# A change to a kernel

A Trainium2 kernel in raw Bass. Each change is traced through the code before it is run; then its result is given, and at the end why.

## The inputs

From the reference program:

~~~python
D_MODEL = 1024
BATCH = 1
SEQ = 256
DEPTH = 2
DEC_BATCH = 8
DEC_SEQ = 8
PAST_LEN = 256
PAGE_SIZE = 128
N_EVEN = (DEPTH + 1) // 2
N_ODD = DEPTH // 2
A_HEADS = 8
A_KV_HEADS = 2
A_HEAD_DIM = D_MODEL // 16
A_WIDTH = A_HEADS * A_HEAD_DIM
ROT_DIM = A_HEAD_DIM // 4
ROPE_THETA = 500000.0
IDX_HEADS = 4
IDX_DIM = A_HEAD_DIM
TOPK_MAX = 256
Q_BLOCK = 128
RET_HEADS = 4
RET_HEAD_DIM = D_MODEL // 8
RET_WIDTH = RET_HEADS * RET_HEAD_DIM
RET_THETA = 10000.0
RET_CHUNK = 128
D_RNN = D_MODEL
RG_BLOCKS = 8
RG_BLOCK_W = D_RNN // RG_BLOCKS
CONV_W = 4
RG_C = 8.0
D_FF = 128 * ((8 * D_MODEL // 3 + 127) // 128)
EPS = 1e-6
N_MOD = 9
EVEN_SIZES = (A_WIDTH, A_KV_HEADS * A_HEAD_DIM, A_KV_HEADS * A_HEAD_DIM, IDX_HEADS * IDX_DIM, IDX_HEADS, IDX_DIM,
              RET_WIDTH, RET_WIDTH, RET_WIDTH, RET_WIDTH)
P_EVEN = sum(EVEN_SIZES)
kernel_name = 'hybrid_dsa_retention_rglru_step'
~~~

The reference program's inputs, by name, type and shape:

~~~text
x_prompt: float32 [1, 256, 1024]
x_sample: float32 [8, 8, 1024]
cache_k: float32 [1, 20, 128, 2, 64]
cache_v: float32 [1, 20, 128, 2, 64]
cache_kidx: float32 [1, 20, 128, 64]
state_ret: float32 [1, 8, 4, 128, 128]
state_conv: float32 [1, 8, 3, 1024]
state_rglru: float32 [1, 8, 1024]
page_table: int32 [8, 2]
c_prompt: float32 [1, 1024]
c_sample: float32 [8, 1024]
w_ada: float32 [2, 1024, 9216]
b_ada: float32 [2, 9216]
g_pre: float32 [2, 3, 1024]
g_post: float32 [2, 3, 1024]
w_ffn_gate: float32 [2, 2, 1024, 2816]
w_ffn_up: float32 [2, 2, 1024, 2816]
w_ffn_down: float32 [2, 2, 2816, 1024]
w_in_even: float32 [1, 1024, 3140]
w_out_even: float32 [1, 1024, 1024]
w_in_odd: float32 [1, 1024, 2048]
w_out_odd: float32 [1, 1024, 1024]
conv_w: float32 [1, 4, 1024]
conv_b: float32 [1, 1024]
w_rg_a: float32 [1, 8, 128, 128]
b_rg_a: float32 [1, 1024]
w_rg_x: float32 [1, 8, 128, 128]
b_rg_x: float32 [1, 1024]
rg_lambda: float32 [1, 1024]
~~~

## The kernel

This version passes the check below. Parts that the changes do not touch are left out, as marked.

~~~python
from contextlib import ExitStack
import numpy as np
import concourse.bass as bass
from concourse import mybir
P = 128
F32 = mybir.dt.float32
F32R = mybir.dt.float32r
I32 = mybir.dt.int32
ALU = mybir.AluOpType
ACT = mybir.ActivationFunctionType
AX = mybir.AxisListType.X
D = 1024
KC = D // P
PTOK = 256
NB, NT = 8, 8
STOK = NB * NT
TOK = PTOK + STOK
NCOND = 1 + NB
FF = 2816
FC = FF // P
HFC = FC // 2
# ... lines 22 to 28 stand in the diff
PAGE = 128
N_PHYS = 20
HD = 64
NH, NKV = 8, 2
NR = NH // NKV
# ... lines 34 to 47 left out
B_V, B_WI = 8, 9
# ... lines 49 to 69 stand in the diff
        self.eng, self.sem, self.n = eng, sem, 0
    def did(self, ins):
        ins.then_inc(self.sem, 1)
        self.n += 1
        return self.n
    def wait(self, at=None):
        self.eng.wait_ge(self.sem, self.n if at is None else at)
# ... lines 77 to 84 left out
def row(ap3, i):
    if isinstance(i, int):
        return ap3[i]
    return ap3[bass.ds(i, 1), :, :].rearrange("o p n -> p (o n)")
def build(nc, t):
    with ExitStack() as ctx:
        sems = {}
        def sem(name):
            if name not in sems:
                sems[name] = ctx.enter_context(nc.semaphore(name))
            return sems[name]
        def sb(name, shape, dt=F32):
            return ctx.enter_context(nc.sbuf_tensor(name, shape, dt))
# ... lines 98 to 115 left out
        w_raw = sb("w_raw", [P, 2, 2048])
        w_hi = [sb(f"w_hi{s}", [P, 2048], F32R) for s in range(2)]
        w_lo = [sb(f"w_lo{s}", [P, 2048], F32R) for s in range(2)]
# ... lines 119 to 121 left out
        relu = rb("relu", [P, 2, 4 * P])
# ... lines 123 to 134 stand in the diff
        rstd = sb("rstd", [P, TOK])
        rms = sb("rms", [P, TOK])
        eps = sb("eps", [P, 1])
        sqacc = sb("sqacc", [P, TOK])
# ... lines 139 to 150 stand in the diff
        B_ADA, B_MOD, B_STAT = (4, 7), 5, 6
        def phase():
            stack = ExitStack()
            return stack, lambda name, shape, dt=F32: stack.enter_context(nc.sbuf_tensor(name, shape, dt))
        stack, pb = phase()
        mid_hi = pb("mid_hi", [P, FC, TOK], F32R)
        mid_lo = pb("mid_lo", [P, FC, TOK], F32R)
# ... lines 158 to 209 left out
        w_landed = [[sem(f"w_landed{s}{h}") for h in range(2)] for s in range(2)]
# ... lines 211 to 220 stand in the diff
        sil_ready = sem("sil_ready")
        gu_free = sem("gu_free")
        mid_high = sem("mid_high")
# ... lines 224 to 226 left out
        y_evac = sem("y_evac")
# ... lines 228 to 231 left out
        xmod_ready = sem("xmod_ready")
# ... lines 233 to 239 stand in the diff
        dve_step = sem("dve_step")
        act_step = sem("act_step")
        SUB = {"down0": 0, "even_out": 1, "down1": 2, "down2": 3, "odd_out": 4, "down3": 5}
        PREP = {"gate0": 0, "even_in": 1, "even_out": 2, "gate1": 3, "gate2": 4, "odd_in": 5,
                "odd_out": 6, "gate3": 7}
        PNORM = {"gate0": 0, "even_in": 1, "gate1": 2, "gate2": 3, "odd_in": 4, "gate3": 5}
        def scale_at(sub, k):
            return CH_L * (sub // 3) + (3 * (sub % 3) + 1) * KC + k
        def shift_at(sub, k):
            return CH_L * (sub // 3) + (3 * (sub % 3)) * KC + k
        def gate_at(sub, k):
# ... lines 251 to 266 stand in the diff
            return ap2.rearrange("p (b t) -> p b t", b=NB)
        p_evac = sem("p_evac")
        rope_mm = sem("rope_mm")
        rope_done = sem("rope_done")
        perm_in, rope_in = sem("perm_in"), sem("rope_in")
        even_in_dma = sem("even_in_dma")
        PB = 4
# ... lines 274 to 293 left out
        pt_done, pt_ready, pv_done, pv_out = sem("pt_done"), sem("pt_ready"), sem("pv_done"), sem("pv_out")
# ... lines 295 to 299 left out
        UNITS = [("p", qt, j) for qt in range(2) for j in range(NR)] + [("s", bh, 0) for bh in range(2)]
        N_PU = 2 * NR
        def unit_keys(u):
            kind, a, _ = UNITS[u]
# ... lines 304 to 307 left out
        def logit_banks(u):
            nk = unit_keys(u)
            if UNITS[u][0] == "p":
# ... lines 311 to 316 stand in the diff
            for dst, src in ((bias_p[:, :, :], t["bias_p"]), (bias_s[:, :], t["bias_s"]),
# ... lines 318 to 321 left out
                gp.dma_start(dst, src).then_inc(even_in_dma, 16)
            gp.dma_start(ones_h[:, :], t["ones_h"]).then_inc(perm_in, 16)
            gp.wait_ge(xn_ready, 8 * (PREP["even_in"] + 1))
# ... lines 325 to 349 left out
        def pe_even(pe, three_passes, w_half, both_blocks):
# ... lines 351 to 391 left out
            def after(b):
# ... lines 393 to 414 left out
                elif b == 19:
                    pe.wait_ge(weighed, 1)
                    for bh in range(2):
# ... lines 418 to 424 stand in the diff
                if b > 1:
# ... lines 426 to 866 left out
        xc_ready = sem("xc_ready")
        conv_ready = sem("conv_ready")
# ... lines 869 to 885 left out
            def tile(c):
                s, j = (base + c) % 2, c % 2
                pe.wait_ge(xc_ready, CR + c - 1)
                if c == 0:
                    both_blocks("odd_in", s, (0, 1), True).then_inc(w_used, 1)
                    return
                for h in range(2):
                    w_half(base + c, h)
                    for k in range(KC):
                        last = three_passes(ps[:, 2 * j + h, 0:TOK], s, (h * KC + k) * P, xn_hi[:, k, :],
                                            xn_lo[:, k, :], k == 0, k == KC - 1)
                    last.then_inc(half_used if h == 0 else w_used, 1)
# ... lines 898 to 1032 left out
        block = ctx.enter_context(nc.Block())
        @block.sync
        def _(sp_):
            def load_w(src, tile, n, width=2048):
                s = slot(n)
                for h, cols in enumerate(halves(width)):
# ... lines 1039 to 1109 stand in the diff
                        at_slot((W_BASE[stage] + j) % 2)
                        load_w(t["pj"], first_tile + 2 * i + j, W_BASE[stage] + 2 * i + j)
# ... lines 1112 to 1129 left out
        def _(pe):
            def three_passes(out, s, w_at, xhi, xlo, start, stop):
                hi = w_hi[s][:, w_at:w_at + P]
                pe.matmul(out, hi, xhi, start=start, stop=False)
                pe.matmul(out, hi, xlo, start=False, stop=False)
                return pe.matmul(out, w_lo[s][:, w_at:w_at + P], xhi, start=False, stop=stop)
            def w_half(n, h):
                pe.wait_ge(w_split, CR + 2 * n + h + 1)
            def both_blocks(stage, s, banks, signal_half=False):
                w_half(W_BASE[stage], 0)
                w_half(W_BASE[stage], 1)
                for k in range(KC):
                    pe.wait_ge(xn_ready, 8 * PREP[stage] + k + 1)
                    for b in range(2):
                        last = three_passes(ps[:, banks[b], 0:TOK], s, (b * KC + k) * P, xn_hi[:, k, :],
                                            xn_lo[:, k, :], k == 0, k == KC - 1)
# ... lines 1146 to 1175 stand in the diff
                    pe.wait_ge(sqx_ready, 8 * s + k + 1)
                    last = pe.matmul(ps[:, B_STAT, 0:TOK], ones_d[:, :], sqx[:, k, :],
                                     start=(k == 0), stop=(k == KC - 1))
                last.then_inc(stat_done, 1)
            def stat_y(stage):
                pe.wait_ge(y_evac, CR + 8 * (SUB[stage] + 1))
                pe.matmul(ps[:, B_STAT, 0:TOK], ones_d[:, :], sqacc[:, :], start=True, stop=True)\
                  .then_inc(stat_done, 1)
            def gate_up(ff):
                stage = f"gate{ff}"
# ... lines 1186 to 1193 stand in the diff
                        else:
                            for b in range(2):
                                w_half(n, b)
                                for k in range(KC):
# ... lines 1198 to 1230 stand in the diff
                        s = (W_BASE[stage] + j) % 2
                        if first and j == 0:
                            pe.wait_ge(y_evac, CR + 8 * SUB[stage])
                            both_blocks(stage, s, (0, 1), True).then_inc(w_used, 1)
                            continue
                        for b in range(2):
                            w_half(W_BASE[stage] + 2 * i + j, b)
                            q = 8 * SUB[stage] + 4 * i + 2 * j + b
                            pe.wait_ge(y_evac, CR + q - 1)
                            for k in range(KC):
                                last = three_passes(ps[:, b, 0:TOK], s, (b * KC + k) * P, xn_hi[:, k, :],
                                                    xn_lo[:, k, :], k == 0, k == KC - 1)
                            last.then_inc(half_used if b == 0 else w_used, 1)
# ... lines 1244 to 1258 stand in the diff
            down(0)
            stat_y("down0")
# ... lines 1261 to 1281 left out
        def _(act):
            def split_w(n, s, width=2048):
                act.wait_ge(w_used, CR + n - 1)
                for h, cols in enumerate(halves(width)):
                    act.wait_ge(w_landed[s][h], 16 * (half_of(n) + 1))
                    act.activation(w_hi[s][:, cols], w_raw[:, s, cols], ACT.Copy).then_inc(w_high, 1)
# ... lines 1288 to 1307 stand in the diff
                act.wait_ge(stat_done, s)
                act.activation(rms[:, :], ps[:, B_STAT, 0:TOK], ACT.Sqrt, bias=eps[:, 0:1]).then_inc(rms_ready, 1)
# ... lines 1310 to 1315 left out
            def modulate(prep):
                sub = PNORM[prep]
                act.wait_ge(coef_ready, 2 * sub + 1)
                for k in range(KC):
                    act.wait_ge(xr_ready, 8 * sub + k + 1)
                    steps.did(act.activation(f[:, k, 0:PTOK], f[:, k, 0:PTOK], ACT.Identity,
                                             scale=modT[:, scale_at(sub, k), 0:1],
                                             bias=modT[:, shift_at(sub, k), 0:1]))
                    steps.wait()
                    act.wait_ge(xmod_ready, 8 * sub + k + 1)
                    act.activation(xn_hi[:, k, :], f[:, k, :], ACT.Copy).then_inc(xn_high, 1)
            def gate_up(ff):
                stage = f"gate{ff}"
                def body(i, first=False):
                    for j in range(2):
                        n, p = W_BASE[stage] + 2 * i + j, FC * ff + 2 * i + j
# ... lines 1332 to 1348 stand in the diff
                               scale=gate_of(stage, m)[:, 0:1])
                act.activation(sq2[:, b, :], ps[:, b, 0:TOK], ACT.Square).then_inc(sq_ready, 1)
            def gate_of(stage, m):
                return at(modT, gate_at(SUB[stage], 0) + m)
# ... lines 1353 to 1359 stand in the diff
                            if not (last and ff == N_FFN - 1 and j == 3):
# ... lines 1361 to 1370 stand in the diff
            def out_projection(stage, done):
                act.wait_ge(coef_ready, 2 * SUB[stage] + 2)
                with act.Fori(0, 2) as i:
                    for j in range(2):
# ... lines 1375 to 1377 left out
                        leave(stage, 8 * SUB[stage] + 4 * i + 2 * j, 0, 4 * i + 2 * j)
# ... lines 1379 to 1403 stand in the diff
            gate_up(0)
# ... lines 1405 to 1408 left out
            root(3)
# ... lines 1410 to 1416 stand in the diff
            root(5)
# ... lines 1418 to 1444 left out
        def _(dve):
            def split_w(n, s, width=2048):
                for h, cols in enumerate(halves(width)):
# ... lines 1448 to 1483 stand in the diff
                dve.wait_ge(rms_ready, s)
                dve.reciprocal(rstd[:, :], rms[:, :]).then_inc(rstd_ready, 1)
                dve.wait_ge(rstd_ready, s)
            def add_residual(stage):
                def add(k):
                    steps.wait(marks[k])
                    dve.tensor_tensor(x[:, k, :], x[:, k, :], f[:, k, :], ALU.add).then_inc(x_ready, 1)
# ... lines 1491 to 1515 left out
            def gate_up(ff):
                stage = f"gate{ff}"
                def body(i, first=False):
                    for j in range(2):
# ... lines 1520 to 1527 stand in the diff
                           .then_inc(gu_free, 1)
# ... lines 1529 to 1539 stand in the diff
                                  per_sample(at(modT, gate_at(SUB[stage], 0) + m)[:, 1:NCOND]), ALU.mult)
                dve.wait_ge(y_evac, CR + q)
                dve.tensor_tensor(sqacc[:, :], sqacc[:, :], sq2[:, b, :], ALU.add).then_inc(y_evac, 1)
            def start_sum():
                steps.did(dve.memset(sqacc[:, :], 0.0))
                steps.wait()
            def down(ff):
# ... lines 1547 to 1565 stand in the diff
                start_sum()
                with dve.Fori(0, 2) as i:
                    for j in range(2):
# ... lines 1569 to 1571 left out
                        dve.wait_ge(w_used, CR + W_BASE[stage] + 2 * i + j + 1)
                        leave(stage, 8 * SUB[stage] + 4 * i + 2 * j + 1, 1, 4 * i + 2 * j + 1)
            def softplus_start():
                z, w = sp[0], sp[2]
                dve.wait_ge(lam_in, 16)
                steps.did(dve.tensor_scalar(w[:, :], lam[:, :], -1.0, None, ALU.mult))
                steps.wait()
                dve.tensor_tensor(z[:, :], w[:, :], lam[:, :], ALU.max).then_inc(sp_e, 1)
            def softplus():
# ... lines 1581 to 1592 left out
                for odd in range(17, 1, -2):
                    steps.did(dve.scalar_tensor_tensor(acc[:, :], acc[:, :], 1.0 / odd, s2_[:, :],
                                                       ALU.add, ALU.mult))
                    steps.wait()
                steps.did(dve.scalar_tensor_tensor(acc[:, :], acc[:, :], 1.0, u[:, :], ALU.add, ALU.mult))
                steps.did(dve.tensor_scalar(w[:, :], w[:, :], 0.0, None, ALU.max))
                steps.wait()
                steps.did(dve.scalar_tensor_tensor(acc[:, :], acc[:, :], 2.0, w[:, :], ALU.mult, ALU.add))
                steps.wait()
# ... lines 1602 to 1627 stand in the diff
            scale_factors(1)
# ... lines 1629 to 1634 left out
            out_projection("even_out", EVEN_IN_TILES)
# ... lines 1636 to 1642 stand in the diff
            gate_up(1)
# ... lines 1644 to 1669 left out
            invert(12)
# ... lines 1671 to 1687 stand in the diff
    inv_a = np.power(np.float32(500000.0), -np.arange(0, 16, 2, dtype=np.float32) / np.float32(16))
    inv_r = np.power(np.float32(10000.0), -np.linspace(0.0, 1.0, 64, dtype=np.float32))
    for kind, starts, half, inv in ((0, (0, HD), 8, inv_a), (1, (0,), 64, inv_r)):
# ... lines 1691 to 1704 left out
    ds = np.maximum(tok[None, :] - tok[:, None], 0)
# ... lines 1706 to 1729 left out
def lay_out(a):
# ... lines 1731 to 1734 left out
    d["b_ada"] = a["b_ada"].reshape(2 * CH_L, P).T
# ... lines 1736 to 1743 stand in the diff
    d["down"] = wd.transpose(0, 4, 1, 3, 2, 5).reshape(N_FFN * 2 * KC, P, HFC * P)
    at_ = np.cumsum([0, 512, 128, 128, 256, 4, 64, 512, 512, 512])
    q0, k0, v0, qi0, wi0, ki0, rq0, rk0, rv0, rg0 = at_
    r = lambda s, n: list(range(s, s + n))
    cols = []
# ... lines 1749 to 1762 left out
    cols = sum([r(P * c, P) + r(D + P * c, P) for c in range(KC)], [])
# ... lines 1764 to 1807 left out
~~~

## The check

Each version is built for the chip and then run in the instruction-level simulator with its race detector on. The run must end, and the outputs must be finite and agree with the reference within bounds. A version can fail by a data race, a semaphore race, a deadlock, NaN or inf, wrong values, a read of memory that it has not written, or a refusal by the build. The simulator fills memory that was never written with NaN and refuses most reads of bytes that still belong to an earlier tile.

## Change 1, to the kernel above

~~~diff
--- before.py
+++ after.py
@@ -22,7 +22,8 @@
 N_FFN = 4
 NMOD = 9
 ADA_COLS = 256
-GROUPS = NMOD * D // ADA_COLS
+A_SLOTS = 6
+A_UNITS = 2 * NMOD
 CH_L = NMOD * KC
 EPS = 1e-6
 PAST = 256
@@ -49,21 +50,33 @@
 B_RQK = 10
 B_RV, B_RG = 18, 22
 EVEN_BLOCKS = 26
-A_FRONT = 8
 EVEN_IN_TILES = EVEN_BLOCKS // 2
 OUT_TILES = KC // 2
 ODD_IN_TILES = KC
 W_BASE = {}
 _n = 0
-for _stage, _count in (("front", A_FRONT), ("gate0", FC), ("down0", 2 * KC), ("even_in", EVEN_IN_TILES),
+for _stage, _count in (("gate0", FC), ("down0", 2 * KC), ("even_in", EVEN_IN_TILES),
                        ("even_out", OUT_TILES), ("gate1", FC), ("down1", 2 * KC),
                        ("gate2", FC), ("down2", 2 * KC), ("odd_in", ODD_IN_TILES),
                        ("odd_out", OUT_TILES), ("gate3", FC), ("down3", 2 * KC)):
     W_BASE[_stage] = _n
     _n += _count
 W_TILES = _n
-A_BASE = {"gate0": 8, "down0": 30, "gate1": 38, "down1": 60, "down2": 68}
-A_GROUPS = 2 * GROUPS
+ADA_PLAN = [("front", 0, 2 * KC)]
+ADA_PLAN += [("gate0", c, 2 - c % 2) for c in range(FC - 1)]
+ADA_PLAN += [("down0", m, 2) for m in range(KC)]
+ADA_PLAN += [("gate1", c, 2 - c % 2) for c in range(FC - 1)]
+ADA_PLAN += [("down1", m, 2) for m in range(KC)]
+ADA_PLAN += [("gate2", c, 1) for c in range(FC - 2)]
+ADA_PLAN += [("down2", m, 2 if m < 6 else 0) for m in range(KC)]
+ADA_PIECES = {}
+_n = 0
+for _stage, _at, _count in ADA_PLAN:
+    ADA_PIECES[_stage, _at] = range(_n, _n + _count)
+    _n += _count
+assert _n == KC * A_UNITS, _n
+def units_at(stage, i):
+    return [p // KC for p in ADA_PIECES.get((stage, i), ()) if p % KC == KC - 1]
 CR = 2
 class Steps:
     def __init__(self, eng, sem):
@@ -123,12 +136,10 @@
         score_p = rb("score_p", [P, 3 * P])
         bias_r = rb("bias_r", [P, 2, KEYS_S])
         under.close()
-        a_raw = sb("a_raw", [P, 2, 1024])
-        a_hi = [sb(f"a_hi{s}", [P, 1024], F32R) for s in range(2)]
-        a_lo = [sb(f"a_lo{s}", [P, 1024], F32R) for s in range(2)]
+        a_raw = sb("a_raw", [P, A_SLOTS, 4 * ADA_COLS])
         modT = sb("modT", [P, 2 * CH_L, NCOND])
-        ada_row = sb("ada_row", [32 + 2 * NCOND, ADA_COLS])
-        c2 = sb("c2", [P, KC, 2 * NCOND], F32R)
+        ada_row = sb("ada_row", [P, ADA_COLS])
+        c32 = sb("c32", [P, KC, 32])
         b_ada = sb("b_ada", [P, 2 * CH_L])
         g_pre = sb("g_pre", [P, 6, KC])
         g_post = sb("g_post", [P, 6, KC])
@@ -139,12 +150,11 @@
         sq2 = sb("sq2", [P, 2, TOK])
         ident = sb("ident", [P, P])
         ones_d = sb("ones_d", [P, P])
-        sel2 = sb("sel2", [32 + 2 * NCOND, 2 * NCOND])
+        sel4 = sb("sel4", [P, 4 * NCOND])
         spl8 = sb("spl8", [P, KC])
         spl8n = sb("spl8n", [P, KC])
         pages = sb("pages", [1, 2 * NB], I32)
         cT = sb("cT", [P, KC, NCOND])
-        cS = sb("cS", [P, KC, NCOND])
         lam = sb("lam", [P, KC])
         sp = [sb(f"sp{i}", [P, KC]) for i in range(5)]
         ps = ctx.enter_context(nc.psum_tensor("ps", [P, 8, 512], F32))
@@ -211,10 +221,11 @@
         w_high = sem("w_high")
         w_split = sem("w_split")
         w_used = sem("w_used")
-        a_landed = [sem(f"a_landed{s}") for s in range(2)]
-        a_high, a_split, a_used = sem("a_high"), sem("a_split"), sem("a_used")
+        a_first = [sem(f"a_first{s}") for s in range(A_SLOTS)]
+        a_landed = [sem(f"a_landed{s}") for s in range(A_SLOTS)]
+        a_used = sem("a_used")
         row_ready = sem("row_ready")
-        row_zero = sem("row_zero")
+        c_zero = sem("c_zero")
         sel_done = sem("sel_done")
         mod_ready = sem("mod_ready")
         coef_ready = sem("coef_ready")
@@ -233,7 +244,7 @@
         xn_high = sem("xn_high")
         xn_ready = sem("xn_ready")
         const_in, sel_in, bada_in = sem("const_in"), sem("sel_in"), sem("bada_in")
-        c_in, c_silu, c_high, c_split = sem("c_in"), sem("c_silu"), sem("c_high"), sem("c_split")
+        c_in, c_silu = sem("c_in"), sem("c_silu")
         sp_e, sp_done = sem("sp_e"), sem("sp_done")
         lam_in = sem("lam_in")
         out_done = sem("out_done")
@@ -251,16 +262,22 @@
             return CH_L * (sub // 3) + (3 * (sub % 3) + 2) * KC + k
         def halves(width):
             return slice(0, 1024), slice(1024, width)
-        DOWN_LOOPS = {0: ((0, 4, True),), 1: ((0, 4, True),), 2: ((0, 2, True), (2, 4, False)), 3: ((0, 4, False),)}
         def down_loops(eng, ff, body):
-            if ff == 2:
-                body(0, True)
-                body(1, True)
-                body(2, False)
+            if ff < N_FFN - 1:
+                for i in range(KC // 2 - 1):
+                    body(i)
             else:
                 with eng.Fori(0, KC // 2 - 1) as i:
-                    body(i, ff < 2)
-            body(KC // 2 - 1, ff < 2, True)
+                    body(i)
+            body(KC // 2 - 1, True)
+        def gate_loops(eng, ff, body):
+            body(0, True)
+            if ff < N_FFN - 1:
+                for i in range(1, HFC):
+                    body(i)
+            else:
+                with eng.Fori(1, HFC) as i:
+                    body(i)
         def per_sample(ap2):
             return ap2.unsqueeze(2).to_broadcast([P, NB, NT])
         def tokens(ap2):
@@ -311,6 +328,12 @@
                 return ps[:, 4 + u % 2, 0:NKV * nk].rearrange("p (g n) -> p g n", g=NKV)
             first = 4 if u == N_PU else 0
             return ps[:, first:first + 2, 0:nk]
+        def ada_loads(gp, stages):
+            for stage, i, _ in ADA_PLAN:
+                if stage in stages:
+                    for p in ADA_PIECES[stage, i]:
+                        gp.wait_ge(a_used, p - A_SLOTS + 1)
+                        gp.dma_start(a_raw[:, p % A_SLOTS, :], row(t["ada"], p)).then_inc(a_landed[p % A_SLOTS], 16)
         def gp_even(gp):
             gp.wait_ge(w_used, CR + W_BASE["even_in"])
             gp.dma_start(perm[:, :, :], t["perm"]).then_inc(perm_in, 16)
@@ -418,7 +441,7 @@
                         last = pe.matmul(ps[0:STOK, 6, 0:KEYS_S], sel_s[:, bh, :], relu[:, 1 - bh, 0:KEYS_S],
                                          start=(bh == 0), stop=(bh == 1))
                     last.then_inc(ixs_done, 1)
-            pe.wait_ge(mod_ready, 1 + (A_BASE["down0"] + KC) // 2)
+            pe.wait_ge(mod_ready, units_at("down0", KC - 1)[-1] + 1)
             pe.wait_ge(perm_in, 32)
             both_blocks("even_in", base % 2, (0, 1), True).then_inc(w_used, 1)
             for b in range(1, EVEN_BLOCKS):
@@ -1039,71 +1062,44 @@
                     if not (isinstance(n, int) and n < 2):
                         sp_.wait_ge(w_split, CR + 2 * n + h - 3)
                     sp_.dma_start(w_raw[:, s, cols], row(src, tile)[:, cols]).then_inc(w_landed[s][h], 16)
-            def load_a(g):
-                for h in range(2):
-                    if not (isinstance(g, int) and g == A_FRONT):
-                        sp_.wait_ge(a_split, CR + 2 * (g - A_FRONT) + h - 1)
-                    sp_.dma_start(a_raw[:, h, :], row(t["ada"], 2 * g + h)).then_inc(a_landed[h], 16)
+            def load_a(p):
+                sp_.wait_ge(a_used, p - A_SLOTS + 1) if p >= A_SLOTS else None
+                sp_.dma_start(a_raw[:, p % A_SLOTS, :], row(t["ada"], p)).then_inc(a_first[p % A_SLOTS], 16)
             def slot(n):
                 return n % 2 if isinstance(n, int) else n_slot[0]
             n_slot = [0]
             def at_slot(s):
                 n_slot[0] = s
-            def load_front(n):
-                s = slot(n)
-                for h, cols in enumerate(halves(2048)):
-                    if not (isinstance(n, int) and n < 2):
-                        sp_.wait_ge(w_split, CR + 2 * n + h - 3)
-                    sp_.dma_start(w_raw[:, s, cols], row(t["ada"], 2 * n + h)).then_inc(w_landed[s][h], 16)
             sp_.dma_start(cT[:, :, :], t["cT"].rearrange("k p c -> p k c")).then_inc(c_in, 16)
-            load_front(0)
-            load_front(1)
+            for p in range(A_SLOTS):
+                load_a(p)
+            sp_.dma_start(sel4[:, :], t["sel4"]).then_inc(sel_in, 16)
+            sp_.dma_start(b_ada[:, :], t["b_ada"]).then_inc(bada_in, 16)
             sp_.dma_start(lam[:, :], t["lam"]).then_inc(lam_in, 16)
-            sp_.dma_start(sel2[:, :], t["sel2"]).then_inc(sel_in, 16)
-            sp_.dma_start(b_ada[:, :], t["b_ada"]).then_inc(bada_in, 16)
             for dst, src in ((g_pre[:, :, :], t["g_pre"]),
                              (g_post[:, :, :], t["g_post"]), (ident[:, :], t["ident"]),
                              (ones_d[:, :], t["ones_d"]),
                              (pages[:, :], t["pages"])):
                 sp_.dma_start(dst, src).then_inc(const_in, 16)
-            with sp_.Fori(1, A_FRONT // 2) as q:
-                for j in range(2):
-                    at_slot(j)
-                    load_front(2 * q + j)
+            for p in range(A_SLOTS, KC):
+                load_a(p)
             sp_.dma_start(x[:, :, :], t["x"].rearrange("k p n -> p k n")).then_inc(const_in, 16)
-            load_a(A_FRONT)
+            for p in range(KC, 2 * KC):
+                load_a(p)
             def gate_loads(ff):
                 stage = f"gate{ff}"
-                for first, lo, hi in ((True, 0, 1), (False, 1, HFC)):
-                    def body(i):
-                        for j in range(2):
-                            at_slot((W_BASE[stage] + j) % 2)
-                            load_w(t["gu"], FC * ff + 2 * i + j, W_BASE[stage] + 2 * i + j)
-                            if stage in A_BASE and not (ff == 0 and first and j == 0):
-                                load_a(A_BASE[stage] + 2 * i + j)
-                    if first:
-                        body(0)
-                    else:
-                        with sp_.Fori(lo, hi) as i:
-                            body(i)
+                def body(i, first=False):
+                    for j in range(2):
+                        at_slot((W_BASE[stage] + j) % 2)
+                        load_w(t["gu"], FC * ff + 2 * i + j, W_BASE[stage] + 2 * i + j)
+                gate_loops(sp_, ff, body)
             def down_loads(ff):
                 stage = f"down{ff}"
-                for lo, hi, ada in DOWN_LOOPS[ff]:
-                    def body(i, first=False):
-                        for m in range(2):
-                            for h in range(2):
-                                j = 2 * m + h
-                                at_slot((W_BASE[stage] + j) % 2)
-                                load_w(t["down"], 2 * KC * ff + 4 * i + j, W_BASE[stage] + 4 * i + j, HFC * P)
-                            if ada and not (first and m == 0):
-                                load_a(A_BASE[stage] + 2 * i + m)
-                    if lo == 0 and stage == "down2":
-                        body(0, True)
-                        lo = 1
-                    with sp_.Fori(lo, hi) as i:
-                        body(i)
-                if stage == "down1":
-                    load_a(A_BASE["down2"])
+                def body(i, last=False):
+                    for j in range(4):
+                        at_slot((W_BASE[stage] + j) % 2)
+                        load_w(t["down"], 2 * KC * ff + 4 * i + j, W_BASE[stage] + 4 * i + j, HFC * P)
+                down_loops(sp_, ff, body)
             def proj_loads(stage, first_tile, count):
                 with sp_.Fori(0, count // 2) as i:
                     for j in range(2):
@@ -1146,30 +1142,29 @@
                         if k == KC - 1 and b == 0 and signal_half:
                             last.then_inc(half_used, 1)
                 return last
-            def ada_product(g, j, front=False):
-                pe.wait_ge(row_ready, CR + g - 1)
-                for h in range(2):
-                    if front:
-                        w_half(g, h)
+            def ada_pieces(stage, i):
+                for p in ADA_PIECES.get((stage, i), ()):
+                    u, k = divmod(p, KC)
+                    if k == 0 and u >= 2:
+                        pe.wait_ge(row_ready, u - 1)
+                    if p < 2 * KC:
+                        pe.wait_ge(a_first[p % A_SLOTS], 16 * (p // A_SLOTS + 1))
                     else:
-                        pe.wait_ge(a_split, CR + 2 * (g - A_FRONT) + h + 1)
-                    for k in range(KC // 2):
-                        at_ = ((KC // 2 * h if front else 0) + k) * ADA_COLS
-                        for part, w in enumerate((w_hi[j], w_lo[j]) if front else (a_hi[h], a_lo[h])):
-                            last = pe.matmul(ps[0:2 * NCOND, B_ADA[j], 0:ADA_COLS], c2[:, KC // 2 * h + k, :],
-                                             w[:, at_:at_ + ADA_COLS], start=(h == k == part == 0),
-                                             stop=(h == part == 1 and k == KC // 2 - 1))
-                    if not front:
-                        last.then_inc(a_used, 1)
-                if front:
-                    last.then_inc(w_used, 1)
-            def ada_transpose(q):
-                pe.wait_ge(row_ready, CR + 2 * q + 2)
-                pe.wait_ge(mod_ready, 1 + q)
-                for c in range(2):
-                    last = pe.matmul(ps[:, B_MOD, 2 * c * NCOND:2 * (c + 1) * NCOND],
-                                     ada_row[:, c * P:(c + 1) * P], sel2[:, :], start=True, stop=True)
-                last.then_inc(sel_done, 1)
+                        pe.wait_ge(a_landed[p % A_SLOTS], 16 * ((p - 2 * KC) // A_SLOTS + 1))
+                    for g in range(4):
+                        last = pe.matmul(ps[32 * g:32 * (g + 1), B_ADA[u % 2], 0:ADA_COLS], c32[:, k, :],
+                                         a_raw[:, p % A_SLOTS, ADA_COLS * g:ADA_COLS * (g + 1)],
+                                         start=(k == 0), stop=(k == KC - 1))
+                    last.then_inc(a_used, 1)
+            def ada_transpose(stage, i):
+                for u in units_at(stage, i):
+                    pe.wait_ge(row_ready, u + 1)
+                    if u:
+                        pe.wait_ge(mod_ready, u)
+                    for c in range(2):
+                        last = pe.matmul(ps[:, B_MOD, 4 * c * NCOND:4 * (c + 1) * NCOND],
+                                         ada_row[:, c * P:(c + 1) * P], sel4[:, :], start=True, stop=True)
+                    last.then_inc(sel_done, 1)
             def stat_x(prep):
                 s = PNORM[prep]
                 for k in range(KC):
@@ -1186,8 +1181,8 @@
                 def body(i, first=False):
                     for j in range(2):
                         n, p, s = W_BASE[stage] + 2 * i + j, FC * ff + 2 * i + j, (W_BASE[stage] + j) % 2
-                        if stage in A_BASE:
-                            ada_product(A_BASE[stage] + 2 * i + j, j)
+                        if ff < N_FFN - 1:
+                            ada_pieces(stage, 2 * i + j)
                         pe.wait_ge(gu_free, CR + p - 1)
                         if first and j == 0:
                             both_blocks(stage, s, (0, 1)).then_inc(w_used, 1)
@@ -1198,33 +1193,31 @@
                                     last = three_passes(ps[:, 2 * j + b, 0:TOK], s, (b * KC + k) * P,
                                                         xn_hi[:, k, :], xn_lo[:, k, :], k == 0, k == KC - 1)
                             last.then_inc(w_used, 1)
-                    if stage in A_BASE:
-                        ada_transpose(A_BASE[stage] // 2 + i)
-                body(0, True)
-                with pe.Fori(1, HFC) as i:
-                    body(i)
+                        if ff < N_FFN - 1:
+                            ada_transpose(stage, 2 * i + j)
+                gate_loops(pe, ff, body)
             def down(ff):
                 stage = f"down{ff}"
                 pe.wait_ge(mid_ready, FC * (ff + 1))
-                for lo, hi, ada in DOWN_LOOPS[ff]:
-                    with pe.Fori(lo, hi) as i:
-                        for m in range(2):
-                            q = 8 * SUB[stage] + 2 * i + m
-                            if ada:
-                                ada_product(A_BASE[stage] + 2 * i + m, m)
-                            pe.wait_ge(y_evac, CR + q - 1)
-                            for h in range(2):
-                                j = 2 * m + h
-                                s, n = (W_BASE[stage] + j) % 2, W_BASE[stage] + 4 * i + j
-                                for k in range(HFC):
-                                    if k in (0, KC):
-                                        w_half(n, k // KC)
-                                    c = HFC * h + k
-                                    last = three_passes(ps[:, m, 0:TOK], s, k * P, mid_hi[:, c, :],
-                                                        mid_lo[:, c, :], c == 0, c == FC - 1)
-                                last.then_inc(w_used, 1)
-                        if ada:
-                            ada_transpose(A_BASE[stage] // 2 + i)
+                def body(i, end=False):
+                    for m in range(2):
+                        q = 8 * SUB[stage] + 2 * i + m
+                        if ff < N_FFN - 1:
+                            ada_pieces(stage, 2 * i + m)
+                        pe.wait_ge(y_evac, CR + q - 1)
+                        for h in range(2):
+                            j = 2 * m + h
+                            s, n = (W_BASE[stage] + j) % 2, W_BASE[stage] + 4 * i + j
+                            for k in range(HFC):
+                                if k in (0, KC):
+                                    w_half(n, k // KC)
+                                c = HFC * h + k
+                                last = three_passes(ps[:, m, 0:TOK], s, k * P, mid_hi[:, c, :],
+                                                    mid_lo[:, c, :], c == 0, c == FC - 1)
+                            last.then_inc(w_used, 1)
+                        if ff < N_FFN - 1:
+                            ada_transpose(stage, 2 * i + m)
+                down_loops(pe, ff, body)
             def out_projection(stage):
                 def body(i, first=False):
                     for j in range(2):
@@ -1244,15 +1237,11 @@
                 body(0, True)
                 with pe.Fori(1, 2) as i:
                     body(i)
-            for s_, v in ((w_used, CR), (a_used, CR), (sel_done, 1)):
-                pe.sem_inc(s_, v)
-            pe.wait_ge(c_split, 1)
+            pe.sem_inc(w_used, CR)
+            pe.wait_ge(c_silu, 1)
             pe.wait_ge(sel_in, 16)
-            pe.wait_ge(row_zero, 1)
-            with pe.Fori(0, A_FRONT // 2) as q:
-                for j in range(2):
-                    ada_product(2 * q + j, j, True)
-                ada_transpose(q)
+            ada_pieces("front", 0)
+            ada_transpose("front", 0)
             pe.wait_ge(const_in, 16 * 6)
             stat_x("gate0")
             gate_up(0)
@@ -1288,20 +1277,12 @@
             def half_of(n):
                 return n // 2 if isinstance(n, int) else n_half[0]
             n_half = [0]
-            def split_a(g):
-                for h in range(2):
-                    act.wait_ge(a_landed[h], 16 * (g - A_FRONT + 1))
-                    act.wait_ge(a_used, CR + 2 * (g - A_FRONT) + h - 1)
-                    act.activation(a_hi[h][:, :], a_raw[:, h, :], ACT.Copy).then_inc(a_high, 1)
-            def ada_copy(q, j, front=False):
-                if front:
-                    act.wait_ge(w_used, CR + 2 * q + j + 1)
-                else:
-                    act.wait_ge(a_used, CR + 4 * q + 2 * (j - A_FRONT) + 2)
-                if j == 0:
-                    act.wait_ge(sel_done, 1 + q)
-                act.activation(ada_row[32 * j:32 * j + 2 * NCOND, :], ps[0:2 * NCOND, B_ADA[j], 0:ADA_COLS],
-                               ACT.Copy).then_inc(row_ready, 1)
+            def ada_copy(stage, i):
+                for u in units_at(stage, i):
+                    act.wait_ge(a_used, KC * (u + 1))
+                    if u:
+                        act.wait_ge(sel_done, u)
+                    act.activation(ada_row[:, :], ps[:, B_ADA[u % 2], 0:ADA_COLS], ACT.Copy).then_inc(row_ready, 1)
             def ahead(stage):
                 split_w(W_BASE[stage] + 1, (W_BASE[stage] + 1) % 2)
             def root(s):
@@ -1332,17 +1313,14 @@
                         if not (first and j == 0):
                             n_half[0] = (W_BASE[stage] + j + 1) // 2 + i
                             split_w(n + 1, (W_BASE[stage] + j + 1) % 2)
-                        if stage in A_BASE:
-                            ada_copy(A_BASE[stage] // 2 + i, j)
-                            split_a(A_BASE[stage] + 2 * i + j + 1)
+                        if ff < N_FFN - 1:
+                            ada_copy(stage, 2 * i + j)
                         act.wait_ge(w_used, CR + n + 1)
                         act.wait_ge(gu_free, CR + p - 1)
                         act.activation(sil[:, j, :], ps[:, 2 * j, 0:TOK], ACT.Silu).then_inc(sil_ready, 1)
                         act.wait_ge(gu_free, CR + p + 1)
                         act.activation(at(mid_hi, 2 * i + j), hbuf[:, j, :], ACT.Copy).then_inc(mid_high, 1)
-                body(0, True)
-                with act.Fori(1, HFC) as i:
-                    body(i)
+                gate_loops(act, ff, body)
             def leave(stage, q, b, m):
                 act.wait_ge(y_evac, CR + q - 1)
                 act.activation(at(f, m)[:, 0:PTOK], ps[:, b, 0:PTOK], ACT.Copy,
@@ -1353,7 +1331,7 @@
             def down(ff):
                 stage = f"down{ff}"
                 act.wait_ge(coef_ready, 2 * SUB[stage] + 2)
-                def body(i, ada, last=False):
+                def body(i, last=False):
                     for m in range(2):
                         for h in range(2):
                             j = 2 * m + h
@@ -1361,10 +1339,8 @@
                                 n_half[0] = (W_BASE[stage] + j + 1) // 2 + 2 * i
                                 split_w(W_BASE[stage] + 4 * i + j + 1, (W_BASE[stage] + j + 1) % 2,
                                         2048 if last and j == 3 else HFC * P)
-                        if ada:
-                            ada_copy(A_BASE[stage] // 2 + i, m)
-                            if not (last and ff == 0 and m == 1 or stage == "down2" and i == 1 and m == 1):
-                                split_a(A_BASE[stage] + 2 * i + m + 1)
+                        if ff < N_FFN - 1:
+                            ada_copy(stage, 2 * i + m)
                         act.wait_ge(w_used, CR + W_BASE[stage] + 4 * i + 2 * m + 2)
                         leave(stage, 8 * SUB[stage] + 2 * i + m, m, 2 * i + m)
                 down_loops(act, ff, body)
@@ -1379,25 +1355,18 @@
                         act.wait_ge(w_used, CR + W_BASE[stage] + 2 * i + j + 1)
                         leave(stage, 8 * SUB[stage] + 4 * i + 2 * j + 1, 1, 4 * i + 2 * j + 1)
             steps = Steps(act, act_step)
-            for s_, v in ((mid_high, CR), (row_ready, CR), (p_evac, PB), (xc_ready, CR)):
+            for s_, v in ((mid_high, CR), (p_evac, PB), (xc_ready, CR)):
                 act.sem_inc(s_, v)
             act.wait_ge(c_in, 16)
-            steps.did(act.activation(cS[:, :, :], cT[:, :, :], ACT.Silu))
-            steps.wait()
-            act.activation(c2[:, :, 0:NCOND], cS[:, :, :], ACT.Copy).then_inc(c_high, 1)
+            act.wait_ge(c_zero, 1)
+            act.activation(c32[:, :, 0:NCOND], cT[:, :, :], ACT.Silu).then_inc(c_silu, 1)
             n_half[0] = 0
-            split_w(0, 0)
-            act.wait_ge(row_zero, 1)
-            with act.Fori(0, A_FRONT // 2) as q:
-                for j in range(2):
-                    n_half[0] = q + j
-                    split_w(2 * q + j + 1, 1 - j)
-                    ada_copy(q, j, True)
             act.wait_ge(sp_e, 1)
             steps.did(act.activation(sp[1][:, :], sp[0][:, :], ACT.Exp, scale=-1.0))
             act.wait_ge(const_in, 16 * 6)
             squares_x("gate0")
-            split_a(A_FRONT)
+            split_w(0, 0)
+            ada_copy("front", 0)
             ahead("gate0")
             root(1)
             modulate("gate0")
@@ -1410,7 +1379,6 @@
             modulate("even_in")
             act_even(act, steps, split_w, n_half)
             out_projection("even_out", EVEN_IN_TILES)
-            split_a(A_BASE["gate1"])
             ahead("gate1")
             root(4)
             squares_x("gate1")
@@ -1448,36 +1416,29 @@
                     dve.wait_ge(w_high, 2 * n + h + 1)
                     dve.tensor_tensor(w_lo[s][:, cols], w_raw[:, s, cols], w_hi[s][:, cols].bitcast(F32),
                                       ALU.subtract).then_inc(w_split, 1)
-            def split_a(g):
-                for h in range(2):
-                    dve.wait_ge(a_high, 2 * (g - A_FRONT) + h + 1)
-                    dve.tensor_tensor(a_lo[h][:, :], a_raw[:, h, :], a_hi[h][:, :].bitcast(F32), ALU.subtract)\
-                       .then_inc(a_split, 1)
-            def ada_bias(q):
-                dve.wait_ge(sel_done, 1 + q + 1)
-                if isinstance(q, int):
-                    dst, bias = modT[:, 4 * q:4 * q + 4, :], b_ada[:, 4 * q:4 * q + 4]
-                else:
-                    dst, bias = modT[:, bass.ds(4 * q, 4), :], b_ada[:, bass.ds(4 * q, 4)]
-                dve.tensor_tensor(dst.rearrange("p (g c) n -> p c g n", g=2),
-                                  ps[:, B_MOD, 0:4 * NCOND].rearrange("p (c g n) -> p c g n", c=2, g=2),
-                                  bias.rearrange("p (g c) -> p c g", g=2).unsqueeze(3)
-                                  .to_broadcast([P, 2, 2, NCOND]), ALU.add).then_inc(mod_ready, 1)
+            def ada_bias(stage, i):
+                for u in units_at(stage, i):
+                    dve.wait_ge(sel_done, u + 1)
+                    dst, bias = modT[:, KC * u:KC * (u + 1), :], b_ada[:, KC * u:KC * (u + 1)]
+                    dve.tensor_tensor(dst.rearrange("p (g c) n -> p c g n", g=4),
+                                      ps[:, B_MOD, 0:8 * NCOND].rearrange("p (c g n) -> p c g n", c=2, g=4),
+                                      bias.rearrange("p (g c) -> p c g", g=4).unsqueeze(3)
+                                      .to_broadcast([P, 2, 4, NCOND]), ALU.add).then_inc(mod_ready, 1)
             def scale_factors(sub):
-                dve.wait_ge(mod_ready, 1 + MOD_GROUPS(sub, 1) // 2)
+                dve.wait_ge(mod_ready, mod_units(sub, 1))
                 m = modT[:, scale_at(sub, 0):scale_at(sub, KC), :]
                 dve.scalar_tensor_tensor(m, m, 1.0, g_pre[:, sub, :].unsqueeze(2).to_broadcast([P, KC, NCOND]),
                                          ALU.add, ALU.mult).then_inc(coef_ready, 1)
                 dve.wait_ge(coef_ready, 2 * sub + 1)
             def gate_factors(sub):
-                dve.wait_ge(mod_ready, 1 + MOD_GROUPS(sub, 2) // 2)
+                dve.wait_ge(mod_ready, mod_units(sub, 2))
                 m = modT[:, gate_at(sub, 0):gate_at(sub, KC), :]
                 dve.scalar_tensor_tensor(m, m, 1.0 if sub % 3 == 1 else 0.5,
                                          g_post[:, sub, :].unsqueeze(2).to_broadcast([P, KC, NCOND]),
                                          ALU.mult, ALU.mult).then_inc(coef_ready, 1)
                 dve.wait_ge(coef_ready, 2 * sub + 2)
-            def MOD_GROUPS(sub, which):
-                return GROUPS * (sub // 3) + 4 * (3 * (sub % 3) + which + 1)
+            def mod_units(sub, which):
+                return NMOD * (sub // 3) + 3 * (sub % 3) + which + 1
             def ahead(stage):
                 split_w(W_BASE[stage] + 1, (W_BASE[stage] + 1) % 2)
             def invert(s):
@@ -1520,8 +1481,6 @@
                         n, p = W_BASE[stage] + 2 * i + j, FC * ff + 2 * i + j
                         if not (first and j == 0):
                             split_w(n + 1, (W_BASE[stage] + j + 1) % 2)
-                        if stage in A_BASE:
-                            split_a(A_BASE[stage] + 2 * i + j + 1)
                         dve.wait_ge(sil_ready, p + 1)
                         dve.wait_ge(mid_high, CR + p - 1)
                         dve.tensor_tensor(hbuf[:, j, :], ps[:, 2 * j + 1, 0:TOK], sil[:, j, :], ALU.mult)\
@@ -1529,11 +1488,9 @@
                         dve.wait_ge(mid_high, CR + p + 1)
                         dve.tensor_tensor(at(mid_lo, 2 * i + j), hbuf[:, j, :],
                                           at(mid_hi, 2 * i + j).bitcast(F32), ALU.subtract).then_inc(mid_ready, 1)
-                    if stage in A_BASE:
-                        ada_bias(A_BASE[stage] // 2 + i)
-                body(0, True)
-                with dve.Fori(1, HFC) as i:
-                    body(i)
+                        if ff < N_FFN - 1:
+                            ada_bias(stage, 2 * i + j)
+                gate_loops(dve, ff, body)
             def leave(stage, q, b, m):
                 dve.wait_ge(sq_ready, q + 1)
                 dve.tensor_tensor(tokens(at(f, m)[:, PTOK:TOK]), tokens(ps[:, b, PTOK:TOK]),
@@ -1547,19 +1504,17 @@
                 stage = f"down{ff}"
                 gate_factors(SUB[stage])
                 start_sum()
-                def body(i, ada, last=False):
+                def body(i, last=False):
                     for m in range(2):
                         for h in range(2):
                             j = 2 * m + h
                             if not (last and ff == N_FFN - 1 and j == 3):
                                 split_w(W_BASE[stage] + 4 * i + j + 1, (W_BASE[stage] + j + 1) % 2,
                                         2048 if last and j == 3 else HFC * P)
-                        if ada and not (last and ff == 0 and m == 1 or stage == "down2" and i == 1 and m == 1):
-                            split_a(A_BASE[stage] + 2 * i + m + 1)
                         dve.wait_ge(w_used, CR + W_BASE[stage] + 4 * i + 2 * m + 2)
                         leave(stage, 8 * SUB[stage] + 2 * i + m, m, 2 * i + m)
-                    if ada:
-                        ada_bias(A_BASE[stage] // 2 + i)
+                        if ff < N_FFN - 1:
+                            ada_bias(stage, 2 * i + m)
                 down_loops(dve, ff, body)
             def out_projection(stage, done):
                 gate_factors(SUB[stage])
@@ -1602,26 +1557,18 @@
                 steps.did(dve.tensor_scalar(spl8[:, :], acc[:, :], -8.0, None, ALU.mult))
                 dve.tensor_scalar(spl8n[:, :], acc[:, :], 8.0, None, ALU.mult).then_inc(sp_done, 1)
             steps = Steps(dve, dve_step)
-            for s_, v in ((w_split, CR), (a_split, CR), (gu_free, CR), (y_evac, CR), (mod_ready, 1),
-                          (rope_done, CR), (conv_ready, CR)):
+            for s_, v in ((w_split, CR), (gu_free, CR), (y_evac, CR), (rope_done, CR), (conv_ready, CR)):
                 dve.sem_inc(s_, v)
-            dve.wait_ge(c_high, 1)
-            dve.tensor_tensor(c2[:, :, NCOND:2 * NCOND], cS[:, :, :], c2[:, :, 0:NCOND].bitcast(F32),
-                              ALU.subtract).then_inc(c_split, 1)
+            dve.memset(c32[:, :, :], 0.0).then_inc(c_zero, 1)
             dve.memset(eps[:, :], EPS)
-            dve.memset(ada_row[:, :], 0.0).then_inc(row_zero, 1)
+            softplus_start()
             split_w(0, 0)
-            softplus_start()
             dve.wait_ge(bada_in, 16)
-            with dve.Fori(0, A_FRONT // 2) as q:
-                for j in range(2):
-                    split_w(2 * q + j + 1, 1 - j)
-                ada_bias(q)
+            ada_bias("front", 0)
             dve.wait_ge(const_in, 16 * 6)
             scale_factors(0)
             ahead("gate0")
             invert(1)
-            split_a(A_FRONT)
             normed("gate0")
             gate_up(0)
             down(0)
@@ -1636,7 +1583,6 @@
             scale_factors(2)
             ahead("gate1")
             invert(4)
-            split_a(A_BASE["gate1"])
             add_residual("even_out")
             invert(5)
             normed("gate1")
@@ -1671,17 +1617,19 @@
             add_residual("down3")
         @block.gpsimd
         def _(gp):
+            ada_loads(gp, ("gate0", "down0"))
             gp.wait_ge(const_in, 16 * 6)
             gp_even(gp)
+            gp.wait_ge(pv_done, len(UNITS))
+            ada_loads(gp, ("gate1", "down1", "gate2", "down2"))
             gp_odd(gp)
 def tables():
     pos = np.concatenate([np.arange(PTOK), np.tile(PAST + np.arange(NT), NB)]).astype(np.float32)
     step = np.concatenate([np.arange(PTOK) % P, np.tile(np.arange(NT), NB)]).astype(np.float32)
     own = np.repeat(np.arange(NB), NT)
     tok = np.tile(np.arange(NT), NB)
-    two = np.tile(np.eye(NCOND), (2, 1))
     out = {"ident": np.eye(P), "ones_d": np.full((P, P), 1.0 / D), "ones_h": np.full((P, P), 1.0 / P),
-           "sel2": np.block([[two, 0 * two], [np.zeros((32 - 2 * NCOND, 2 * NCOND))], [0 * two, two]])}
+           "sel4": np.kron(np.eye(4), np.eye(32, NCOND))}
     perm = np.zeros((P, 2, P))
     rope = np.zeros((P, 4, TOK))
     rope[:, 0] = 1.0
@@ -1736,8 +1684,8 @@
     d["g_pre"] = a["g_pre"].reshape(6, KC, P).transpose(2, 0, 1)
     d["g_post"] = a["g_post"].reshape(6, KC, P).transpose(2, 0, 1)
     d["pages"] = a["page_table"].reshape(1, 2 * NB).astype(np.int32)
-    w = a["w_ada"].reshape(2, 2, KC // 2, P, GROUPS, ADA_COLS)
-    d["ada"] = w.transpose(0, 4, 1, 3, 2, 5).reshape(2 * GROUPS * 2, P, KC // 2 * ADA_COLS)
+    w = a["w_ada"].reshape(2, KC, P, NMOD, 4 * ADA_COLS)
+    d["ada"] = w.transpose(0, 3, 1, 2, 4).reshape(KC * A_UNITS, P, 4 * ADA_COLS)
     gu = np.stack([a["w_ffn_gate"].reshape(N_FFN, KC, P, FC, P), a["w_ffn_up"].reshape(N_FFN, KC, P, FC, P)])
     d["gu"] = gu.transpose(1, 4, 3, 0, 2, 5).reshape(N_FFN * FC, P, 2 * KC * P)
     wd = a["w_ffn_down"].reshape(N_FFN, 2, HFC, P, KC, P)
~~~

### Trace

1. The diff in order.
- Constants: `A_SLOTS = 6`, `A_UNITS = 18`; stage "front" leaves `W_BASE`; `ADA_PLAN`, `ADA_PIECES` and `units_at` are new.
- SBUF: `a_raw` becomes [P,6,1024]; `a_hi/a_lo` go; `ada_row` [P,256]; `c2` becomes `c32` [P,8,32] in F32; `sel4` replaces `sel2`; `cS` goes.
- Semaphores: `a_first[6]` and `c_zero` are new, `a_landed` grows to 6; `a_split` and `c_split` go.
- Loops: `down_loops` and `gate_loops` unroll for ff<3.
- GpSimd: `ada_loads`. SP: `load_a`, loads restructured.
- PE: `ada_pieces` (banks 4/7), `ada_transpose` (bank 5). ACT: `ada_copy`. DVE: `ada_bias`, `mod_units`.
- Startup order; tables `sel4` and `ada`.

2. Piece count. front 16; gate0 c=0..20 gives 11*2+10=32; down0 16; gate1 32; down1 16; gate2 20; down2 12. The sum is 144 = 8*18, so the assert holds. Units finished: front 0-1, gate0 2-5, down0 6-7, gate1 8-11, down1 12-13, gate2 14-15, down2 16-17.

3. Are modulations ready when asked for? `mod_units(0,1)`=2 after front; gate 0 needs 3, done in gate0; sub 1 needs 5 and 6, done in gate0; scale sub 2 needs 8, after down0; gate 2 needs 9, in gate1; sub 3 needs 11 and 12, in gate1; sub 4 needs 14 and 15; sub 5 needs 17 and 18, after down2. Each unit is produced in an earlier stage than its factor. `pe_even` waits for `units_at("down0", 7)[-1] + 1` = 8, matching piece 63.

4. Slots. SP loads p=0..15 with `a_used >= p-5`. PE waits `a_first[p % 6]` at 16*(p//6+1): p=0 → 16, p=6 → 32, p=15 (slot 3) → 48. GpSimd starts at p=16, slot 4, after `a_used >= 11`, which covers piece 10, the previous owner. PE waits `a_landed[4] >= 16`; p=22, slot 4, wants 32; p=143, slot 5, wants 16*(127//6+1)=352. Loads into slot 5 from GpSimd are 17,23,...,143, 22 of them, 352. Could two DMAs on one semaphore be in flight? A slot's next load is issued only after PE consumed the last, and PE had waited its full count. Separate semaphores for the SP and GpSimd queues keep the counts unmixed.

5. The products. `c32[:, k, :]` is K=128, M=32; the moving operand is 256 fp32 columns; output is partitions 32g..32g+31, one bank. All are F32. The Trainium skill's TensorE page places column tiles at 0/32/64/96, matching this. `start=(k == 0)` is given per g; the PSUM page says clearing is per bank and quadrant, so the four interleaved groups do not clear each other. `last.then_inc(a_used)` on g=3 covers the others, since matmuls complete in program order. Columns 9..31 of `c32` are zeroed by the memset; ACT writes 0:9 after `c_zero`; PE waits `c_silu`. `ada_row` is therefore fully written over 128 partitions.

6. Transpose and layout. `sel4` = kron(eye(4), eye(32,9)) is [128,36]. Output column 9g+n is row 32g+n, at 36c. Two writes occupy 0:72 of bank 5. `ada_bias` reads 0:8*9=72 as (c g n) and writes chunk 2g+c; weight column 256g+128c+m is chunk 2g+c. Host: (2,KC,P,9,1024) transposed (0,3,1,2,4) gives row (layer*9+mod)*8+k, exactly piece p. Bias chunks 8u.. agree with `scale_at(0,0)`=8, unit 1.

7. Bank reuse. Unit u's first piece waits `row_ready >= u-1`, so unit u-2 has been copied from that bank. In gate0 c=10, pieces 31 and 32 are in one trip: 32 opens unit 4 in bank 4 and needs `row_ready` 3 (unit 2, copied at c=4). The copy of unit 3 reads bank 7 meanwhile. `ada_copy` waits `sel_done >= u` before overwriting `ada_row`; the transpose waits `mod_ready >= u` before overwriting bank 5. Unit 16 spans gate2 and down2 in bank 4; between them PE uses banks 0-3 only. Entering gate1, does unit 8 hit a bank still read by the even phase? PE has waited `y_evac` through `even_out`, which ACT and DVE reach after their even work.

8. Startup for a cycle. SP issues cT, six pieces, sel4, b_ada, lam and five constants unblocked; pieces 6,7 need `a_used` 1,2; then x makes `const_in` 96. For the front pieces PE needs only `c_silu`, `sel_in` and their loads. ACT: `c_in`, `c_zero`, then `sp_e`; DVE reaches `softplus_start` before `split_w(0,0)`, so no mutual wait. ACT then takes squares, `split_w(0,0)`, whose tile SP loads after piece 15 (`a_used >= 10`), then copies units 0 and 1. PE has run all 16 pieces without ACT: u=0,1 skip the row wait. DVE `ada_bias` follows `sel_done` 1, 2. It closes.

9. Gate trip at c=4: PE does pieces 22,23, product n=4, then the transpose waiting `row_ready` 3. ACT splits n+1=5 (`w_used >= CR+4`, tiles 0-3), copies unit 2, waits tile 4. DVE does its product, then bias. PE never needs that bias until unit 3. Last trip c=21 has no pieces. Down m: ACT splits tile 2m+2 after tile 2m+1's predecessor is used, then copies; DVE bias comes after `leave`. No ring.

10. Weight tiles without front. Every base falls by 8, so parity stays. Tile 0,1 loads have no wait; n=2,h=0 waits `w_split >= 3`, the first split after the CR of 2. `half_of(n)` = n//2 with integers matches the per-slot landings.

11. Overlay. `under.close()` precedes `a_raw`, so `a_raw` may share bytes with `relu`, `score_p`, `bias_r`. Old 8+8+8 KiB equals new 24 KiB, so following tensors shift only from `c32` on, a couple of hundred bytes. Before even: ACT and DVE, in the last trip of `down(0)`, wait `w_used` of all down0 tiles, after pieces 48-63 were read. After: `gp.wait_ge(pv_done, len(UNITS))`, 10 units, before piece 64. Readers of score, bias and relu feed the softmax that precedes the last PV product; the increments of `pv_done` are in left-out lines.

12. GpSimd blocking: `gp_odd` starts after piece 143 is issued (`a_used >= 138`, in down2), before odd_in. Pieces 16-63 precede `gp_even`, whose first wait is for down0's end anyway. Neither delays something earlier stages need, as far as printed.

13. Forecast: no printed line yields a fault. The riskiest access is the GpSimd refill of `a_raw` over even-phase buffers, closed by `gp.wait_ge(pv_done, len(UNITS))`; second is the column-tiled fp32 product at partition 96. A pass is expected.

Verdict before the run: it passes the check (chance of passing: 82 in 100).

### Result

The version passed the check. It also gave the right result on a Trainium2 chip.

## Why change 1 passed

A near version failed with a data race:

~~~text
PsumBankConflict: PSUM bank conflict (core 0): Activation READ(ps) and the earlier PE WRITE(ps) both use PSUM bank 4, partitions 0-31, and nothing orders them: the earlier instruction is PE instruction #61 and engine Activation is only synchronized with PE instructions through #40.
Prior Instruction I-984 :  PE Matmult wait:S[a_first3]>=48 out=[dt.float32@ps_set+2304:[[4096, 32], [1, 256]]] in=[dt.float32@a_raw_set+3072:[[6144, 128], [1, 256]], dt.float32@c32_set+224:[[256, 128], [1, 32]]] start_tensor_calc=False stop_tensor_calc=True tile_size=(128, 32) tile_position=(0, 0) 
[cut]
~~~

From that version to this one:

~~~diff
--- before.py
+++ after.py
@@ -159,5 +159,5 @@
         sp = [sb(f"sp{i}", [P, KC]) for i in range(5)]
         ps = ctx.enter_context(nc.psum_tensor("ps", [P, 8, 512], F32))
-        B_ADA, B_MOD, B_STAT = 4, 5, 6
+        B_ADA, B_MOD, B_STAT = (4, 7), 5, 6
         def phase():
             stack = ExitStack()
@@ -1152,7 +1152,6 @@
                     else:
                         pe.wait_ge(a_landed[p % A_SLOTS], 16 * ((p - 2 * KC) // A_SLOTS + 1))
-                    half = ADA_COLS * (u % 2)
                     for g in range(4):
-                        last = pe.matmul(ps[32 * g:32 * (g + 1), B_ADA, half:half + ADA_COLS], c32[:, k, :],
+                        last = pe.matmul(ps[32 * g:32 * (g + 1), B_ADA[u % 2], 0:ADA_COLS], c32[:, k, :],
                                          a_raw[:, p % A_SLOTS, ADA_COLS * g:ADA_COLS * (g + 1)],
                                          start=(k == 0), stop=(k == KC - 1))
@@ -1284,6 +1283,5 @@
                     if u:
                         act.wait_ge(sel_done, u)
-                    half = ADA_COLS * (u % 2)
-                    act.activation(ada_row[:, :], ps[:, B_ADA, half:half + ADA_COLS], ACT.Copy).then_inc(row_ready, 1)
+                    act.activation(ada_row[:, :], ps[:, B_ADA[u % 2], 0:ADA_COLS], ACT.Copy).then_inc(row_ready, 1)
             def ahead(stage):
                 split_w(W_BASE[stage] + 1, (W_BASE[stage] + 1) % 2)
~~~

Two units' products are in flight at once: after the unit 0 pieces PE goes straight on to unit 1, because `if k == 0 and u >= 2` asks for no `row_ready`. ACT starts the unit 0 copy on `act.wait_ge(a_used, KC * (u + 1))`, that is 8, but behind `split_w(0, 0)`, whose tile SP loads after `a_used >= 10`, so PE may be anywhere in pieces 10 to 15. `B_ADA[u % 2]` with `(4, 7)` keeps that copy in bank 4 and those writes in bank 7. Unit 2 returns to bank 4 only after `pe.wait_ge(row_ready, u - 1)`, so the copy of unit 0 has finished.

The near version separated the units only by `half` inside bank 4. Its message shows this: wait `a_first3` >= 48 is piece 15 (15 // 6 + 1 = 3), `c32_set+224` is k = 7, and `ps_set+2304` is 4*512 + 256, the upper half. ACT was synchronised only through PE #40. The ACT read is likely unit 0's copy, as the message does not print its columns. Disjoint columns do not help: the PSUM page says a bank is to be guarded by bank × quadrant, and the message applies the same rule. The differing lines are exactly the bank choice, the product and the copy.

The trace in hindsight. Step 7 decided it: two banks, with `row_ready >= u-1` before reuse. It did not spell out that unit 1's products overlap unit 0's copy, though step 8 noted that `u=0,1 skip the row wait`. Step 11 is right that the shift starts from `c32` on, but its "a couple of hundred bytes" is false for the tensors between `c32` and `cS`: `c32` adds 448 bytes per partition over `c2`, the shift is 512 after `sel4`, and it falls to 224 only once `cS` is gone. Step 11 rested on left-out lines for the `pv_done` increments and the overlay's readers, and step 7 on left-out even-phase code. The pass settles both for the simulator, and the chip run gave the right result with them and with the column-tiled product.

To carry over. When a product for the next unit runs while another engine copies out the previous one, check that the two sit in different PSUM banks (or quadrants), not merely different columns, and that a wait orders the copy before that bank is written again.
